# A change to a kernel

A Trainium2 kernel in raw Bass. Each change is traced through the code before it is run; then its result is given, and at the end why.

## The inputs

From the reference program:

~~~python
D_MODEL = 1024
BATCH = 1
SEQ = 128
DEPTH = 2
DEC_BATCH = 1
DEC_SEQ = 512
PAST_LEN = 128
GRID_W = 64
HEAD_DIM = 64
H_A = 6
NA_ROWS = 8
NA_COLS = 16
NA_QCOLS = 16
NA_KCOLS = 32
H_B = 4
DQK_B = 32
DV_B = 64
H_C = 6
KV_C = 2
MIX_WIDTH = H_A * HEAD_DIM + H_B * DV_B + H_C * HEAD_DIM
IN_SIZES = (H_A * HEAD_DIM, H_A * HEAD_DIM, H_A * HEAD_DIM,
            H_B * 2 * DQK_B, H_B * 2 * DQK_B, H_B * DV_B,
            H_C * HEAD_DIM, KV_C * HEAD_DIM, KV_C * HEAD_DIM)
IN_WIDTH = sum(IN_SIZES)
N_KEYS = 128
N_EXPERTS = N_KEYS * N_KEYS
PEER_HEADS = 8
PEER_TOPK = 16
PEER_DQ = 256
PEER_TOK_BLOCK = 128
Q_BLOCK = 128
ROPE_THETA = 10000.0
EPS = 1e-6
kernel_name = "hybrid_dit_prefix_natten_diff_gqa_peer"
_drawn_inputs = setup_inputs
def setup_inputs(seed: int = 0) -> dict:
    key = jax.random.key(seed)
    ks = jax.random.split(key, 24)
    f32 = jnp.float32
    def nrm(k, shape, s=1.0):
        return jax.random.normal(k, shape, f32) * s
    return {
        "x_prompt": nrm(ks[0], (BATCH, SEQ, D_MODEL)),
        "x_sample": nrm(ks[1], (DEC_BATCH, DEC_SEQ, D_MODEL)),
        "cache_a_k": nrm(ks[2], (DEC_BATCH, DEPTH, PAST_LEN, H_A, HEAD_DIM)),
        "cache_a_v": nrm(ks[3], (DEC_BATCH, DEPTH, PAST_LEN, H_A, HEAD_DIM)),
        "cache_b_k": nrm(ks[4], (DEC_BATCH, DEPTH, PAST_LEN, H_B, 2, DQK_B)),
        "cache_b_v": nrm(ks[5], (DEC_BATCH, DEPTH, PAST_LEN, H_B, DV_B)),
        "cache_c_k": nrm(ks[6], (DEC_BATCH, DEPTH, PAST_LEN, KV_C, HEAD_DIM)),
        "cache_c_v": nrm(ks[7], (DEC_BATCH, DEPTH, PAST_LEN, KV_C, HEAD_DIM)),
        "c": nrm(ks[8], (DEC_BATCH, D_MODEL)),
        "c_ctx": nrm(ks[9], (D_MODEL,)),
        "w_mod": nrm(ks[10], (DEPTH, D_MODEL, 6 * D_MODEL), 0.5 * D_MODEL ** -0.5),
        "b_mod": nrm(ks[11], (DEPTH, 6 * D_MODEL), 0.02),
        "norm_g": 1.0 + nrm(ks[12], (DEPTH, 2, D_MODEL), 0.1),
        "w_in": nrm(ks[13], (DEPTH, D_MODEL, IN_WIDTH), D_MODEL ** -0.5),
        "w_out": nrm(ks[14], (DEPTH, MIX_WIDTH, D_MODEL), MIX_WIDTH ** -0.5),
        "na_rpb": nrm(ks[15], (DEPTH, H_A, 2 * NA_ROWS - 1, 2 * NA_COLS - 1), 0.1),
        "diff_lambda": nrm(ks[16], (DEPTH, 4, DQK_B), 0.1),
        "diff_subln": 1.0 + nrm(ks[17], (DEPTH, DV_B), 0.1),
        "gqa_qk_norm": 1.0 + nrm(ks[18], (DEPTH, 2, HEAD_DIM), 0.1),
        "peer_wq": nrm(ks[19], (DEPTH, D_MODEL, PEER_HEADS * PEER_DQ), D_MODEL ** -0.5),
        "peer_keys": nrm(ks[20], (DEPTH, PEER_HEADS, 2, N_KEYS, PEER_DQ // 2), (PEER_DQ // 2) ** -0.5),
        "peer_u": nrm(ks[21], (DEPTH, N_EXPERTS, D_MODEL), D_MODEL ** -0.5),
        "peer_v": nrm(ks[22], (DEPTH, N_EXPERTS, D_MODEL), PEER_HEADS ** -0.5),
        "final_g": 1.0 + nrm(ks[23], (D_MODEL,), 0.1),
    }
def setup_inputs(seed=0):
    import zlib
    import numpy as np
    out = dict(_drawn_inputs(seed))
    spreads = {}
    factors = {'cache_a_k': 3.011,
     'cache_c_k': 6.179,
     'cache_c_v': 5.4,
     'na_rpb': 8.0,
     'diff_lambda': 6.379,
     'diff_subln': 2.975}
    for name, (base, spread) in spreads.items():
        noise = np.random.default_rng([zlib.crc32(name.encode()), seed]).standard_normal(out[name].shape)
        drawn = base * np.exp(spread * noise) if base else spread * noise
        out[name] = jnp.asarray(drawn.astype(out[name].dtype))
    for name, factor in factors.items():
        out[name] = (out[name] * factor).astype(out[name].dtype)
    return out
~~~

## The kernel

This version passes the check below. Parts that the changes do not touch are left out, as marked.

~~~python
import math
from contextlib import ExitStack
import numpy as np
import concourse.bass as bass
from concourse import mybir
F32 = mybir.dt.float32
U32 = mybir.dt.uint32
ALU = mybir.AluOpType
ACT = mybir.ActivationFunctionType
AX_X = mybir.AxisListType.X
P = 128
D = 1024
KC = D // P
L = 2
NLAT, NCTX = 512, 128
TOK = NLAT + NCTX
LT = NLAT // P
NB = TOK // P
GRID_W, ROWS = 64, NLAT // 64
EPS = 1e-6
NEG = -1.0e30
LOWEST = -3.0e38
CQ, CK, BQ, BK, AQ, AK = 0, 3, 4, 6, 8, 11
NQK = 14
VW = 768
NV = VW // P
NWIN = NQK + NV
B_SCALE = 32.0 ** -0.5
COL_SPAN = ((0, 256, 0), (0, 384, 256), (128, 384, 256), (256, 256, 640))
HEADS, TOPK, NK = 8, 16, 128
HC = 2 * HEADS
NE = NK * NK
SLOTS = HEADS * TOPK
NBUF = 6
NDIAG = 4
LEAD = 12
STEP = 2
EXP_SLOT = 106
NMOD = 48
MQ = 4
MW = KC * P // MQ
NCHUNK = NMOD // 8
RING = 4
POSTS = 12
POST = (("norm", 0), ("turn", 4), ("norm", 1), ("turn", 5), ("norm", 2), ("turn", 6), ("norm", 3), ("turn", 7),
        ("turn", 0), ("turn", 1), ("turn", 2), ("turn", 3))
NORM_AT = [s for s, (what, _) in enumerate(POST) if what == "norm"]
NPROB = 8
CONSTS = [("ident", 128), ("ones", 128), ("pairsum", 128), ("rotB", 128), ("rotC", 128),
          ("iota16", 16), ("mask", 112)]
TABLES = [("cosC", 512), ("sinC", 512), ("cosB", 512), ("sinB", 512)]
COLS = [("bmod", L * NMOD), ("gain", L * 2 * KC), ("fgain", KC), ("qkgain", L * 2), ("subln", L)]
def offsets(parts):
    out, at = {}, 0
    for name, n in parts:
        out[name] = at
        at += n
    return out, at
CO, NCONST = offsets(CONSTS)
TO, NTABLE = offsets(TABLES)
FO, NCOLS = offsets(COLS)
# ... lines 62 to 83 left out
def span(m):
    return COL_SPAN[m["t"]][0:2] if m["kind"] == "A" else (0, NLAT)
def width(m):
    return span(m)[1] + NCTX
MAPS, ITEMS, UNITS = attention_plan()
NMAP, NITEM, NUNIT = len(MAPS), len(ITEMS), len(UNITS)
NPAIR = NMAP // 2
A_PAIRS = sum(m["kind"] == "A" for m in MAPS) // 2
A_MAPS = 2 * A_PAIRS
MOD_PAIR = 2
MOD_CYCLE = 5
GELU_C = math.sqrt(2.0 / math.pi)
GELU_S = math.sqrt(0.044715) / GELU_C
BSUM_AT = 33
ROOT_AT = BSUM_AT + 3
O_AT = 5 * 512 + 192
BY_LAST = {it["last"]: i for i, it in enumerate(ITEMS)}
UNIT_BY_LAST = {ITEMS[u["last"]]["last"]: i for i, u in enumerate(UNITS)}
def pair_items(k):
    return [BY_LAST[n] for n in (2 * k, 2 * k + 1) if n in BY_LAST] if 0 <= k < NPAIR else []
def turn_wide(i):
    return width(ITEMS[i]) == TOK
def turn_at(i):
    return 4 * 512 if ITEMS[i]["hh"] == 0 else 5 * 512 + 384 if turn_wide(i) else 6 * 512
def turn_place(i, b):
    return (b + 1) % NB if ITEMS[i]["hh"] and turn_wide(i) else b
def turn_order(items):
    inner = [(i, b) for i in items for b in range(min(width(ITEMS[i]) // P, NB - 1))]
    return inner, [(i, NB - 1) for i in items if turn_wide(i)]
def narrow(k):
    return width(MAPS[2 * k]) <= 512
def score_home(k, x):
    return 2 * x + (k % 2 if narrow(k) else 0)
def score_free(k):
    if k == 0 or (k == 1 and narrow(0) and narrow(1)):
        return None
    return k - 2 if narrow(k) and narrow(k - 1) else k - 1
def pair_unit(k):
    return UNIT_BY_LAST.get(2 * k + 1) if 0 <= k < NPAIR else None
def shares(n, places):
    return [(i + 1) * n // places - i * n // places for i in range(places)]
FRONT_BLOCKS = ([0] * 3 + [2] * 10 + [0] * 13 + [2] * 4 + [0] * 3 + [2] * 8 + [0])
FRONT = len(FRONT_BLOCKS)
PICKS = 39
PARTS = (1, 3, 5, 7)
# ... lines 129 to 131 left out
        parts, held = [], 0
# ... lines 133 to 145 left out
PICK_PAIRS = 10
FRONT_P, FRONT_A = front_parts()
FRONT_FIRST, FRONT_GAP, PICK_FIRST, PICK_GAP = 12, 8, 10, 2.5
DVE_LATER, ACT_LATER = 4, 6
def front_places(l, later):
    at = {}
    if l + 1 < L:
        spots = [FRONT_FIRST + FRONT_GAP * n for n in range(FRONT)]
        spots += [SLOTS * (LT - 1) + PICK_FIRST + int(PICK_GAP * n) for n in range(PICKS)]
    else:
        spots = [FRONT_FIRST + FRONT_GAP * n for n in range(3)]
    for g in spots:
        place = divmod(g + later, SLOTS)
        at[place] = at.get(place, 0) + 1
    return at
ROW_CALLS = [dict(P=[0] * NWIN, A=[0] * PICK_PAIRS + shares(68, NPAIR - PICK_PAIRS), O=shares(23, KC),
                  Q=shares(38, HC)),
             dict(P=shares(28, NWIN), A=shares(60, NPAIR), O=shares(12, KC), Q=shares(29, HC))]
assert all(sum(map(sum, x.values())) == SLOTS + 1 for x in ROW_CALLS)
def ctx_buffers(l):
    phase = [("A" if k < A_PAIRS else "B") if p == "A" else p for p in "PAOQ"
             for k, n in enumerate(ROW_CALLS[l][p]) for _ in range(n)]
    sets = {"P": (0, 1, 2), "A": (0, 1, 2, 3), "B": (0, 1, 2, 3, 4, 5), "O": (0, 1, 2, 3, 4, 5), "Q": (0, 1, 2)}
    buf, before, last = [], [], {}
    for s in range(SLOTS):
        now = set(sets[phase[s]]) & set(sets[phase[max(s - 4, 0)]])
        b = min(sorted(now), key=lambda x: last.get(x, -1))
        buf.append(b)
        before.append(last.get(b))
        last[b] = s
    return buf, before
CTX_BUF = [ctx_buffers(l) for l in range(L)]
MOD_P = {0: (0, 1, 2, 3), 1: (4, 5, 6, 7)}
def project_mods(l, i):
    c, r = divmod(i, 3)
    return [(0, 8 * (c + 2) + j) for j in MOD_P.get(r, ())] if l == 0 and c < 4 else []
def pair_mods(l, k):
    c, r = divmod(k - MOD_PAIR, MOD_CYCLE)
    if l + 1 == L or k < MOD_PAIR or c >= NCHUNK or r > 2:
        return []
    return [(l + 1, 8 * c + j) for j in range(3 * r, min(3 * r + 3, 8))]
def pair_chunk(l, k, r):
    c, x = divmod(k - MOD_PAIR, MOD_CYCLE)
    return c if l + 1 < L and k >= MOD_PAIR and c < NCHUNK and x == r else None
def front_blocks(l):
    blocks = [("cwin", l, i) for i in range(NWIN)] + [("cwout", l, i) for i in range(KC)]
    blocks = iter(blocks + [("cwq", l, i) for i in range(HC)])
    return [[next(blocks) for _ in range(n)] for n in FRONT_BLOCKS] + [[]] * PICKS
# ... lines 194 to 213 left out
BLOCK = block_plan()
ORDER = list(BLOCK)
# ... lines 216 to 233 left out
USE = ctx_uses()
ROOTS = ("norm1", "cn", "bn", "norm2")
EXPS = {"A": 2, "B": 6, "C": 8}
LAST_BLOCK = {"proj": "cwin", "out": "cwout", "q": "cwq"}
MM = {key: n for n, key in enumerate(key for key in USE if key[0] not in LAST_BLOCK)}
def ctx_root(l, what):
    return len(ROOTS) * l + ROOTS.index(what) + 1
def build(nc, a):
    with ExitStack() as ctx:
        def sb(name, shape, dt=F32):
            return ctx.enter_context(nc.sbuf_tensor(name, shape, dt))
        def sem(name):
            return ctx.enter_context(nc.semaphore(name))
        xT = sb("xT", [P, KC, TOK])
        ring = sb("ring", [P, RING, KC, P])
        const = sb("const", [P, NCONST])
        cols = sb("cols", [P, NCOLS])
        modT = sb("modT", [P, L, NMOD, 2])
# ... lines 252 to 259 left out
        WORK = 42112
        work = sb("work", [P, WORK])
        def at(off, *shape):
            n = int(np.prod(shape))
            assert off + n <= WORK
            ap = work[:, off:off + n]
            names = "abcd"[:len(shape)]
            if len(shape) > 1:
                ap = ap.rearrange(f"p ({' '.join(names)}) -> p {' '.join(names)}",
                                  **{x: s for x, s in zip(names, shape)})
            return ap
        Q_AT, K_AT, H_AT, T_AT, O_AT_ = 0, 10240, 19200, 24320, 26880
        R_AT, M_AT, X_AT, TAIL = 30976, 37120, 38144, 41088
# ... lines 273 to 276 left out
        BIAS = K_AT + 1536
# ... lines 278 to 295 left out
        KEYS = act_at + 3 * P
# ... lines 297 to 299 left out
        def pick_space(alt_at, small, rest):
            return dict(alt_at=alt_at, alt=at(alt_at, HC * P), cand=at(alt_at + HC * P, HC * P),
                        top=at(small, HEADS, 2, TOPK), topi=at(small + 256, HEADS * 2 * TOPK).bitcast(U32),
                        topf=at(small + 512, HEADS, 2, TOPK), sel=at(small + 768, P),
                        seli=at(small + 896, P).bitcast(U32), hi=at(rest, P).bitcast(U32),
                        route=at(rest + P, 2, P), gsum=at(rest + 3 * P, 2 * HEADS))
# ... lines 306 to 308 left out
        rows = [at(x, 2 * D) for x in (T_AT, O_AT_, O_AT_ + 2 * D, R_AT, R_AT + 2 * D, R_AT + 4 * D)]
        diag = at(T_AT + 2 * D, NDIAG, P)
        ysum = at(M_AT, D)
# ... lines 312 to 316 left out
        def front_space(h_, qk_, v_, prob_, probT_, o_, keys_, scores_):
            return dict(h=at(h_, KC, P), qk=at(qk_, NQK, P), v=at(v_, VW), prob=at(prob_, KC, P),
                        probT=at(probT_, 6, P), sd=at(probT_, 4 * P), o=at(o_, KC, P), keys=at(keys_, HC, P),
                        scores=at(scores_, HC, P), qT=at(prob_, 2, 4, P), cvar=at(prob_ + 4 * P, 4 * P),
                        bvar=at(h_, 3, 2 * P))
# ... lines 322 to 325 left out
        KEYS_BEFORE = [None] + [LT * l - (l - 1) - 3 for l in range(1, L)]
        psum = ctx.enter_context(nc.psum_tensor("psum", [P, 8, 512], F32))
        flat = psum[:].rearrange("p b n -> p (b n)")
        pair = [psum[:, 2 * i:2 * i + 2, :].rearrange("p b n -> p (b n)") for i in range(3)]
        def mod_home(l, c):
            if l == 0:
                return (3 + c, psum[:, 5, 0:16]) if c < 2 else (5, psum[:, 5, 256:272])
            return 7, psum[:, 7, 256:272]
        def score(k, x):
            return flat[:, 512 * score_home(k, x):512 * score_home(k, x) + TOK]
        def post_out(p):
            return psum[:, 3 + p % 2, :]
        def con(name, p=P):
            return const[0:p, CO[name]:CO[name] + dict(CONSTS)[name]]
        iota4 = con("iota16").unsqueeze(1).unsqueeze(1).to_broadcast([P, 2, TOPK, TOPK])
        def tab(name):
            return table[:, TO[name]:TO[name] + 512]
        def col(name, i):
            return cols[:, FO[name] + i:FO[name] + i + 1]
# ... lines 345 to 425 left out
        def mm(*key):
            if key[0] in LAST_BLOCK:
                return done(LAST_BLOCK[key[0]], key[1], 4 * key[2] + 3)
            return ctx_mm, MM[key] + 1
        def rd(*key):
            return ctx_read[USE[key] % 2], USE[key] // 2 + 1
        def cbank(*key):
            return psum[:, 6 + USE[key] % 2, :]
        def cblocks(*key):
            return cbank(*key).rearrange("p (c t) -> p c t", t=P)
        def exps(l, kind):
            return ctx_exp, 8 * l + EXPS[kind]
        def done(*key):
            return freed[BLOCK[key] % RING], BLOCK[key] // RING + 1
        PROJ = NWIN + HC
        ROOTS_L = 2 + 4
        def roots(l, i):
            return l * ROOTS_L + i + 1
        def row_count(l, m):
            before = l * sum(x % NBUF == m % NBUF for x in range(SLOTS * LT))
            return before + m // NBUF + 1
        ctx_x = xT[:, :, NLAT:TOK]
        N_INPUTS = 4
        def go(front, n):
            for _ in range(n):
                next(front)
        block = ctx.enter_context(nc.Block())
        @block.sync
        def _(sp):
            for dst, src in ((cT[:], a["cT"]), (const[:], a["const"]), (cols[:], a["cols"]),
                             (lam[:], a["lam"].partition_broadcast(P))):
                sp.dma_start(dst, src).then_inc(inputs_in, 16)
            sp.dma_start(xT[:], a["xT"]).then_inc(residual_in, 16)
            def keys_and_values(l):
                C = spaces[l]
                sp.wait_ge(*rd("proj", l, 4))
                sp.wait_ge(ctx_fin, 2 * l + 1)
                for j, (ch, n) in enumerate(((CK, 1), (BK, 2), (AK, 3))):
                    sp.dma_start(a["out_kT"][l, :, (0, 1, 3)[j]:(0, 1, 3)[j] + n],
                                 C["qk"][:, ch:ch + n, :]).then_inc(kv_stored, 16)
                sp.dma_start(a["out_v"][l], C["v"]).then_inc(kv_stored, 16)
                if l:
                    sp.wait_ge(expert_ready, (LT - 1) * (l - 1) + 1)
                sp.dma_start(C["keys"], a["keysT"][l]).then_inc(ctx_keys_in, 16)
# ... lines 470 to 484 left out
        def _(pe):
            def take(*key):
                n = BLOCK[key]
                pe.wait_ge(landed[n % RING], 16 * (n // RING + 1))
                return ring[:, n % RING]
            def release(last, *key):
                last.then_inc(freed[BLOCK[key] % RING], 1)
            def mod_tile(l, j):
                c, k = j // KC, j % KC
                w = take("mod", l, j).rearrange("p c m -> p (c m)")
                if k == 0 and NCHUNK * l + c >= 2:
                    pe.wait_ge(mod_read, NCHUNK * l + c)
                for x in range(MQ):
                    last = pe.matmul(psum[32 * x:32 * x + 2, mod_home(l, c)[0], 0:MW], cT[:, k, :],
                                     w[:, MW * x:MW * x + MW], start=(k == 0), stop=(k == KC - 1))
                release(last, "mod", l, j)
            def mod_turn(l, c):
                pe.wait_ge(mod_row, NCHUNK * l + c + 1)
                if NCHUNK * l + c:
                    pe.wait_ge(mod_read, NCHUNK * l + c)
                out = mod_home(l, c)[1]
                for i in range(KC):
                    last = pe.transpose(out[:, 2 * i:2 * i + 2], mrow[0:2, i * P:(i + 1) * P],
                                        const[0:2, CO["ident"]:CO["ident"] + 2])
                last.then_inc(mod_turned, 1)
            def square_sum(ni, c):
                pe.wait_ge(sq_ready, KC * ni + c + 1)
                pe.matmul(psum[:, 2, :], con("ones"), sq[:, c % 2, :], start=(c == 0),
                          stop=(c == KC - 1)).then_inc(sum_step, 1)
            def norm(ni):
                for c in range(KC - 1 if ni % 2 else 0, KC):
                    square_sum(ni, c)
            def opening():
                for c in range(KC):
                    square_sum(0, c)
                    for j in (2 * c, 2 * c + 1):
                        mod_tile(0, j)
                    if c == 5:
                        mod_turn(0, 0)
                mod_turn(0, 1)
            def post(l, p):
                what, ch = POST[p]
                if p >= 2:
                    pe.wait_ge(post_fin, POSTS * l + p - 1)
                if what == "norm":
                    pe.wait_ge(c_sq, 4 * l + ch + 1)
                    pe.matmul(psum[:, 2, :], con("pairsum"), sq[:, ch % 2, :], start=True,
                              stop=True).then_inc(post_mm, 1)
                else:
                    pe.wait_ge(proj_evac, PROJ * l + ch + 1)
                    rot = con("rotC" if ch < BQ else "rotB")
                    pe.matmul(post_out(p), rot, qk[:, ch, :], start=True, stop=True).then_inc(post_mm, 1)
# ... lines 537 to 562 left out
            def attention(l, front):
# ... lines 564 to 566 left out
                for k in range(NPAIR + 2):
# ... lines 568 to 586 left out
                    if u is not None:
# ... lines 588 to 593 left out
                        for b in range(nb):
                            for hh in range(2):
                                vs = slice(it["vcol"] - 64 + 64 * hh, it["vcol"] + 64 * hh)
                                v = vc[:, vs] if b == nb - 1 else vN[:, span(it)[0] // P + b, vs]
                                last = pe.matmul(flat[64 * hh:64 * hh + 64, O_AT:O_AT + P], v,
# ... lines 599 to 607 left out
                    for i, b in inner + outer:
                        if (i, b) in outer[:1] and u is not None:
                            pe.wait_ge(o_evac, NUNIT * l + u + 1)
                        at_ = turn_at(i) + turn_place(i, b) * P
                        first, end = ITEMS[i]["first"], ITEMS[i]["last"]
                        for n in range(first, end + 1):
                            last = pe.matmul(flat[:, at_:at_ + P], prob[:, n % NPROB, b * P:(b + 1) * P],
                                             shares_[:, n % 4, :], start=(n == first), stop=(n == end))
                        if b == width(ITEMS[i]) // P - 1:
# ... lines 617 to 621 left out
                    if BSUM_AT <= k < BSUM_AT + 2:
                        b = k - BSUM_AT
                        pe.wait_ge(b_sq, 2 * l + b + 1)
                        if b:
                            pe.wait_ge(bn_var, 2 * l + b)
                        pe.matmul(psum[:, 7, :], con("pairsum"), bsq[:, b, :], start=True, stop=True).then_inc(bn_mm, 1)
                    if l == 0 and k < NPAIR:
                        go(front, FRONT_A[k])
            def out_projection(l):
                pe.wait_ge(o_evac, NUNIT * (l + 1))
                pe.wait_ge(bn_fin, 2 * (l + 1))
                for c in range(KC):
                    if c >= 2:
                        pe.wait_ge(wout_added, KC * l + c - 1)
                    w = take("wout", l, c)
                    for k in range(KC):
                        last = pe.matmul(psum[:, c % 2, :], w[:, k, :], oT[:, k, :], start=(k == 0), stop=(k == KC - 1))
                    release(last, "wout", l, c)
                    if c >= 1:
                        square_sum(2 * l + 1, c - 1)
            def queries(l):
                for s in range(HC + 1):
                    if s < HC:
                        if s >= 2:
                            pe.wait_ge(proj_evac, PROJ * l + NWIN + s - 1)
                        w = take("wq", l, s)
                        for k in range(KC):
                            if s == 0:
                                pe.wait_ge(h_done, KC * (2 * l + 1) + k + 1)
                            last = pe.matmul(psum[:, s % 2, :], w[:, k, :], h[:, k, :], start=(k == 0), stop=(k == KC - 1))
                        release(last, "wq", l, s)
                    if s >= 1:
                        r = s - 1
                        if r == 0:
                            pe.wait_ge(keys_in, 16 * (l + 1))
                        pe.wait_ge(proj_evac, PROJ * l + NWIN + r + 1)
                        if r >= 2:
                            pe.wait_ge(scores_in, HC * l + r - 1)
                        for t in range(LT):
                            last = pe.matmul(psum[:, 2 + r % 2, t * P:(t + 1) * P], qTb[:, r % 2, t * P:(t + 1) * P],
                                             keys[:, r, :], start=True, stop=True)
                        last.then_inc(keyscore, 1)
            def turn_rows(l, t):
                if t:
                    pe.wait_ge(dot_done, SLOTS * (LT * l + t))
                for c in range(KC):
                    last = pe.transpose(pair[0][:, c * P:(c + 1) * P], h[:, c, t * P:(t + 1) * P], con("ident"))
                last.then_inc(h_turned, 1)
            def turn_sum(l, t):
                pe.wait_ge(sum_out, LT * l + t + 1)
                for c in range(KC):
                    last = pe.transpose(pair[1 + t % 2][:, c * P:(c + 1) * P], ysum[:, c * P:(c + 1) * P], con("ident"))
                last.then_inc(sum_turned, 1)
            def experts(l, front):
                places = front_places(l, 0)
                pe.wait_ge(scores_in, HC * (l + 1))
                turn_rows(l, 0)
                for t in range(LT):
                    out = pair[1 + t % 2]
                    if t >= 2:
                        pe.wait_ge(y_added, LT * l + t - 1)
                    for s in range(SLOTS):
                        n = SLOTS * (LT * l + t) + s
                        if s == 4 and t > 0:
                            turn_sum(l, t - 1)
                        if s == SLOTS - 2 and t + 1 < LT:
                            turn_rows(l, t + 1)
                        pe.wait_ge(diag_done, n + 1)
                        for half in range(2):
                            cols_ = slice(512 * half, 512 * half + 512)
                            last = pe.matmul(out[:, cols_], diag[:, n % NDIAG, :],
                                             rows[(SLOTS * t + s) % NBUF][:, D + 512 * half:D + 512 * half + 512],
                                             start=(s == 0), stop=(s == SLOTS - 1))
                        last.then_inc(row_used, 1)
                        go(front, places.get((t, s), 0))
                turn_sum(l, LT - 1)
            def begin(*key):
                u = USE[key]
                if u >= 2:
                    pe.wait_ge(ctx_read[u % 2], u // 2)
                return cbank(*key)
            def ctx_square_sum(l, i):
                out = begin("sq", l, i)
                pe.wait_ge(ctx_sq, ctx_root(l, ROOTS[3 * i]))
                for c in range(KC):
                    last = pe.matmul(out[:, 0:P], con("ones"), spaces[l]["prob"][:, c, :], start=(c == 0),
                                     stop=(c == KC - 1))
                last.then_inc(ctx_mm, 1)
            def ctx_block(out, what, l, i, x, turned=False):
                w = take(what, l, i)
                for k in range(KC):
                    one, two = (x[:, k, :], w[:, k, :]) if turned else (w[:, k, :], x[:, k, :])
                    last = pe.matmul(out, one, two, start=(k == 0), stop=(k == KC - 1))
                release(last, what, l, i)
            def ctx_scores(l, kind, i, q0, k0, kp, kn, chunks):
                out = begin("s" + kind, l, i)
                C = spaces[l]
                for ch in range(chunks):
                    last = pe.matmul(out[:, ch * P:(ch + 1) * P], C["qk"][kp:kp + kn, q0 + ch, :],
                                     C["qk"][kp:kp + kn, CK if kind == "C" else k0 + ch, :], start=True, stop=True)
                last.then_inc(ctx_mm, 1)
            def ctx_turns(l, kind, maps):
                for hh in range(2):
                    out = begin("t" + kind, l, hh)
                    for j, m in enumerate(maps[hh]):
                        last = pe.transpose(out[:, j * P:(j + 1) * P], spaces[l]["prob"][:, m, :], con("ident"))
                    last.then_inc(ctx_mm, 1)
            def ctx_values(l, kind, chunks, vcol):
                out = begin("v" + kind, l, 0)
                pe.wait_ge(*rd("t" + kind, l, 0))
                pe.wait_ge(*rd("t" + kind, l, 1))
                for hh in range(2):
                    for ch in range(chunks):
                        at_ = vcol(ch, hh)
                        last = pe.matmul(out[64 * hh:64 * hh + 64, ch * P:(ch + 1) * P], spaces[l]["v"][:, at_:at_ + 64],
                                         spaces[l]["probT"][:, 3 * hh + ch, :], start=True, stop=True)
                last.then_inc(ctx_mm, 1)
            def ctx_keyscores(l, u):
                out = begin("ks", l, u)
                pe.wait_ge(*rd("q", l, u))
                if u == 0:
                    pe.wait_ge(ctx_keys_in, 16 * (l + 1))
                for j in range(4):
                    last = pe.matmul(out[:, j * P:(j + 1) * P], spaces[l]["qT"][:, u % 2, j, :],
                                     spaces[l]["keys"][:, 4 * u + j, :], start=True, stop=True)
                last.then_inc(ctx_mm, 1)
            def ctx_front(l):
                if l:
                    pe.wait_ge(ctx_added, SLOTS * l)
                    for half in range(2):
                        out = begin("sum", l, half)
                        for c in range(4):
                            i = 4 * half + c
                            last = pe.transpose(out[:, c * P:(c + 1) * P], csum[:, i * P:(i + 1) * P], con("ident"))
                        last.then_inc(ctx_mm, 1)
                yield
# ... lines 758 to 762 left out
                C = spaces[l]
                pe.wait_ge(ctx_h, 2 * l + 1)
                for g in range(5):
                    if g == 2:
                        out = begin("cn", l, 0)
                        pe.wait_ge(ctx_sq, ctx_root(l, "cn"))
                        pe.matmul(out, con("pairsum"), C["prob"][:, 0:4, :], start=True, stop=True).then_inc(ctx_mm, 1)
                    out = begin("proj", l, g)
                    for j in range(4):
# ... lines 772 to 801 left out
                pe.wait_ge(ctx_sq, ctx_root(l, "bn"))
                pe.matmul(out[:, 0:2 * P], con("pairsum"), C["bvar"][:, 0, :], start=True, stop=True).then_inc(ctx_mm, 1)
                yield
                yield
# ... lines 806 to 857 left out
        def _(act):
# ... lines 859 to 862 left out
            def mod_copy(l, c):
                act.wait_ge(*done("mod", l, KC * c + KC - 1))
                if NCHUNK * l + c:
                    act.wait_ge(mod_turned, NCHUNK * l + c)
                for x in range(MQ):
                    last = act.activation(mrow[0:2, MW * x:MW * x + MW],
                                          psum[32 * x:32 * x + 2, mod_home(l, c)[0], 0:MW], ACT.Copy)
                last.then_inc(mod_row, 1)
            def square(ni, c):
                if c >= 2:
                    act.wait_ge(sum_step, KC * ni + c - 1)
                act.activation(sq[:, c % 2, :], xT[:, c, 0:NLAT], ACT.Square).then_inc(sq_ready, 1)
            def norm(ni):
                if ni == 0:
# ... lines 877 to 886 left out
                if ni < 2 * L:
                    l, m = ni // 2, 3 * KC * (ni % 2)
                    for c in range(KC):
                        act.wait_ge(y_mult, KC * ni + c + 1)
                        act.activation(h[:, c, :], h[:, c, :], ACT.Identity, bias=modT[:, l, m + c, 0:1],
                                       scale=modT[:, l, m + KC + c, 0:1]).then_inc(h_done, 1)
            def root(l, i):
                act.wait_ge(var_ready, roots(l, i))
                act.activation(var, var, ACT.Sqrt).then_inc(sd_ready, 1)
# ... lines 896 to 962 left out
            def out_projection(l, slots):
                for c in range(KC):
                    act.wait_ge(wout_added, KC * l + c + 1)
                    square(2 * l + 1, c)
                    go(slots, ROW_CALLS[l]["O"][c])
# ... lines 968 to 981 left out
            def softmax_exp(l, t):
                act.wait_ge(sub_ready, LT * l + t + 1)
                act.activation(lat_pick["sel"], lat_pick["sel"], ACT.Exp).then_inc(gexp_ready, 1)
            def sum_copy(l, t):
                act.wait_ge(row_used, SLOTS * (LT * l + t + 1))
                if t > 0:
                    act.wait_ge(sum_turned, LT * l + t)
                act.activation(ysum, pair[1 + t % 2], ACT.Copy).then_inc(sum_out, 1)
            def experts(l, front):
                places = front_places(l, ACT_LATER)
                softmax_exp(l, 0)
                for t in range(LT):
                    for s in range(0, SLOTS, 2):
                        n = SLOTS * (LT * l + t) + s
                        if s == 4 and t > 0:
                            sum_copy(l, t - 1)
                        if s == EXP_SLOT and t + 1 < LT:
                            softmax_exp(l, t + 1)
                        act.wait_ge(dot_done, n + 2)
                        act.activation(act_out[:, s:s + 2], act_in[:, s:s + 2], ACT.Gelu_apprx_tanh).then_inc(gelu_done, 1)
                        act.wait_ge(gelu_done, n // 2 + 1)
                        for k in range(2):
                            act.activation(coef[:, s + k:s + k + 1], act_out[:, s + k:s + k + 1], ACT.Copy,
                                           scale=weight[:, t % 2, s + k:s + k + 1]).then_inc(coef_done, 1)
                        for k in range(2):
                            act.wait_ge(coef_done, n + k + 1)
                            if n + k >= NDIAG:
                                act.wait_ge(row_used, n + k - NDIAG + 1)
                            act.activation(diag[:, (n + k) % NDIAG, :], con("ident"), ACT.Copy,
                                           scale=coef[:, s + k:s + k + 1]).then_inc(diag_done, 1)
                        go(front, places.get((t, s), 0) + places.get((t, s + 1), 0))
                sum_copy(l, LT - 1)
# ... lines 1014 to 1027 left out
            def ctx_copy(out, key, scale=1.0, lo=0, n=None, last=True):
                n = int(np.prod(out.shape[1:])) if n is None else n
                act.wait_ge(*mm(*key))
                src = cbank(*key)[:, lo:lo + n]
                if len(out.shape) == 3:
                    src = src.rearrange("p (c t) -> p c t", t=P)
                ins = act.activation(out, src, ACT.Copy, scale=scale)
                if last:
                    ins.then_inc(rd(*key)[0], 1)
            def ctx_exps(l, kind, i, n):
                C = spaces[l]
                act.wait_ge(*rd("s" + kind, l, i))
                maps = C["prob"][:, n * i:n * i + n, :]
                act.activation(maps, maps, ACT.Exp).then_inc(ctx_exp, 1)
            def ctx_square(l, what, out, x):
                act.activation(out, x, ACT.Square).then_inc(ctx_sq, 1)
            def ctx_sqrt(l, what, key, x):
                act.wait_ge(*rd(*key))
                act.activation(x, x, ACT.Sqrt).then_inc(ctx_sd, 1)
            def ctx_front(l):
                C = spaces[l]
# ... lines 1049 to 1141 left out
            def ctx_key_copy(l, u):
                if l and u == 0:
                    act.wait_ge(expert_ready, (LT - 1) * (l - 1) + 2)
                ctx_copy(spaces[l]["scores"][:, 4 * u:4 * u + 4, :], ("ks", l, u))
# ... lines 1146 to 1158 left out
        def _(dve):
            links, pick_links = [0], [0]
            def link(ins):
                links[0] += 1
                ins.then_inc(dve_chain, 1)
                dve.wait_ge(dve_chain, links[0])
            def pick_link(ins):
                pick_links[0] += 1
                ins.then_inc(pick_chain, 1)
                dve.wait_ge(pick_chain, pick_links[0])
# ... lines 1169 to 1172 left out
            link(dve.tensor_tensor(lprod[:], lam[:, :, 0:4:2, :], lam[:, :, 1:4:2, :], ALU.mult))
            dve.tensor_reduce(lsum[:], lprod[:], AX_X, ALU.add).then_inc(lam_sum, 1)
            dve.wait_ge(lam_exp, 1)
            link(dve.tensor_tensor(nlam[:], lsum[:, :, 1], lsum[:, :, 0], ALU.subtract))
            for l in range(L):
                init = 0.8 - 0.6 * math.exp(-0.3 * l)
                dve.tensor_scalar(nlam[:, l:l + 1], nlam[:, l:l + 1], -init, None, ALU.add).then_inc(lam_ready, 1)
                dve.tensor_scalar(col("qkgain", 2 * l), col("qkgain", 2 * l), 0.125, None, ALU.mult)
                link(dve.tensor_scalar(col("subln", l), col("subln", l), 1.0 - init, None, ALU.mult))
            def mod_add(l, c):
                dve.wait_ge(mod_turned, NCHUNK * l + c + 1)
                out = modT[:, l, KC * c:KC * c + KC, :]
                b = cols[:, FO["bmod"] + NMOD * l + KC * c:FO["bmod"] + NMOD * l + KC * c + KC]
                dve.tensor_tensor(out, mod_home(l, c)[1].rearrange("p (i s) -> p i s", s=2),
                                  b.unsqueeze(2).to_broadcast([P, KC, 2]), ALU.add).then_inc(mod_read, 1)
                if c in (1, 4):
                    gcol = FO["gain"] + KC * (2 * l + c // 3)
                    dve.wait_ge(mod_read, NCHUNK * l + c + 1)
                    link(dve.scalar_tensor_tensor(out, out, 1.0, cols[:, gcol:gcol + KC].unsqueeze(2).to_broadcast(
                        [P, KC, 2]), ALU.add, ALU.mult))
            def root(l, i, ps, n):
                dve.tensor_scalar(var, ps, 1.0 / n, EPS, ALU.mult, ALU.add).then_inc(var_ready, 1)
                dve.wait_ge(sd_ready, roots(l, i))
                link(dve.reciprocal(rs, var))
            def norm(ni):
                l, half = ni // 2, ni % 2
                dve.wait_ge(sum_step, KC * (ni + 1))
                if ni == 0:
                    dve.tensor_scalar(var, psum[:, 2, :], 1.0 / D, EPS, ALU.mult, ALU.add).then_inc(var_ready, 1)
                    mod_add(0, 0)
                    dve.wait_ge(sd_ready, 1)
# ... lines 1204 to 1213 left out
                for c in range(KC):
                    dve.tensor_tensor(h[:, c, :], xT[:, c, 0:NLAT], rs, ALU.mult).then_inc(y_mult, 1)
            def project(l, front, slots):
                for i in range(NWIN):
                    if l == 0:
                        go(front, sum(FRONT_P[i][:-1]))
                    if i >= 5:
                        posts(l, (i - 5,) if i < 17 else ())
                    if l == 0 and i % 3 == 2 and i // 3 < 4:
                        mod_add(0, 2 + i // 3)
                    if l == 0:
                        go(front, FRONT_P[i][-1])
                    go(slots, ROW_CALLS[l]["P"][i])
            def posts(l, ps):
                for p in ps:
# ... lines 1229 to 1234 left out
                    else:
# ... lines 1236 to 1241 left out
                        link(dve.tensor_tensor(x, x, tab("cos" + kind), ALU.mult))
                        dve.tensor_tensor(x, x, rot_out, ALU.add).then_inc(post_fin, 1)
            def attention(l, front, slots):
                dve.wait_ge(bias_ready, 6 * (l + 1))
# ... lines 1246 to 1264 left out
                        dve.tensor_scalar(shares_[:, n % 4, :], con("ident"), stat[:, 2, s:s + 1],
                                          nlam[:, l:l + 1] if second else 1.0, ALU.mult, ALU.mult).then_inc(share_set, 1)
# ... lines 1267 to 1272 left out
            def extras(l, k):
                if pair_chunk(l, k, 4) is not None:
                    mod_add(l + 1, pair_chunk(l, k, 4))
                if BSUM_AT < k <= BSUM_AT + 2:
                    b = k - BSUM_AT - 1
                    dve.wait_ge(bn_mm, 2 * l + b + 1)
                    dve.tensor_scalar(bsq[:, b, :], psum[:, 7, :], 1.0 / 64, EPS, ALU.mult, ALU.add).then_inc(bn_var, 1)
                if ROOT_AT < k <= ROOT_AT + 4:
                    i = k - ROOT_AT - 1
# ... lines 1282 to 1288 left out
            def out_projection(l, slots):
                for c in range(KC):
                    dve.wait_ge(*done("wout", l, c))
                    x = xT[:, c, 0:NLAT]
                    dve.scalar_tensor_tensor(x, psum[:, c % 2, :], modT[:, l, 2 * KC + c, 0:1], x, ALU.mult,
                                             ALU.add).then_inc(wout_added, 1)
                    go(slots, ROW_CALLS[l]["O"][c])
            def queries(l, slots):
                for s in range(HC + 2):
                    if s >= 2:
                        dve.wait_ge(scores_in, HC * l + s - 1)
                        first_keys(s - 2)
                        if s % 2:
                            first_head((s - 3) // 2)
                    if s < HC:
                        go(slots, ROW_CALLS[l]["Q"][s])
            alt, cand, top, topi, topf, sel, seli, hi, route, gsum = (
                lat_pick[x] for x in "alt cand top topi topf sel seli hi route gsum".split())
            def first_keys(r):
                src, spare = scores[:, 0, r, :], alt[:, r * P:(r + 1) * P]
                vals = top.rearrange("p h c k -> p (h c) k")[:, r, :]
                idx = topi[:, r * TOPK:(r + 1) * TOPK]
                link(dve.max(vals[:, 0:8], src))
                dve.max_index(idx[:, 0:8], vals[:, 0:8], src)
                link(dve.match_replace(spare, vals[:, 0:8], src, LOWEST))
                link(dve.max(vals[:, 8:16], spare))
                last = dve.max_index(idx[:, 8:16], vals[:, 8:16], spare)
                if r % 2:
                    link(last)
            def first_head(h_):
# ... lines 1319 to 1340 left out
                dve.scalar_tensor_tensor(expert[:, 0, slots], route[:, 0, slots], float(NK), route[:, 1, slots],
                                         ALU.mult, ALU.add).then_inc(first_ready, 1)
            def topk(src, spare, vals, idx, n):
                for r in range(n):
# ... lines 1345 to 1364 left out
            def choose(S, src, out, sub, ready):
# ... lines 1366 to 1372 left out
                pick_link(dve.tensor_tensor(c4, top[:, :, 0, :].unsqueeze(3).to_broadcast([P, HEADS, TOPK, TOPK]),
                                            top[:, :, 1, :].unsqueeze(2).to_broadcast([P, HEADS, TOPK, TOPK]), ALU.add))
                yield
                dve.tensor_copy(S["topf"].rearrange("p h c k -> p (h c k)"), S["topi"])
# ... lines 1377 to 1389 left out
                pick_link(dve.tensor_copy(route[:, 1, :], S["seli"]))
                for half, buf in ((0, alt), (1, cand)):
                    eq = buf.rearrange("p (s a) -> p s a", a=TOPK)
                    last = dve.tensor_tensor(eq, route[:, half, :].unsqueeze(2).to_broadcast([P, P, TOPK]),
                                             con("iota16").unsqueeze(1).to_broadcast([P, P, TOPK]), ALU.is_equal)
                    yield
                pick_link(last)
                for half, buf in ((0, alt), (1, cand)):
                    eq = buf.rearrange("p (h s a) -> p h s a", h=HEADS, a=TOPK)
                    last = dve.tensor_tensor(eq, eq, S["topf"][:, :, half, :].unsqueeze(2).to_broadcast(
                        [P, HEADS, TOPK, TOPK]), ALU.mult)
                    yield
                pick_link(last)
                for half, buf in ((0, alt), (1, cand)):
                    last = dve.tensor_reduce(route[:, half, :], buf.rearrange("p (s a) -> p s a", a=TOPK), AX_X,
                                             ALU.add)
                    yield
                pick_link(last)
                dve.scalar_tensor_tensor(out, route[:, 0, :], float(NK), route[:, 1, :], ALU.mult,
                                         ALU.add).then_inc(ready, 1)
            def first_weights(l):
                s2 = sel.rearrange("p (h k) -> p h k", h=HEADS)
                link(dve.tensor_copy(gsum[:, 0:HEADS], s2[:, :, 0]))
                dve.tensor_tensor(s2, s2, gsum[:, 0:HEADS].unsqueeze(2).to_broadcast([P, HEADS, TOPK]),
                                  ALU.subtract).then_inc(sub_ready, 1)
                slot_weights(lat_pick, weight[:, 0, :], gexp_ready, LT * l + 1)
            def slot_weights(S, out, ready, count):
                s2 = S["sel"].rearrange("p (h k) -> p h k", h=HEADS)
                g = S["gsum"][:, 0:HEADS]
                dve.wait_ge(ready, count)
                link(dve.tensor_reduce(g, s2, AX_X, ALU.add))
                link(dve.reciprocal(g, g))
                return dve.tensor_tensor(out.rearrange("p (h k) -> p h k", h=HEADS), s2,
                                         g.unsqueeze(2).to_broadcast([P, HEADS, TOPK]), ALU.mult)
            def experts(l, front):
                done_ = [0]
                places = front_places(l, DVE_LATER)
                def dots(t, n):
                    for s in range(done_[0], min(done_[0] + n, SLOTS)):
                        i = SLOTS * (LT * l + t) + s
                        if s == 0:
                            dve.wait_ge(h_turned, LT * l + t + 1)
                        m = SLOTS * t + s
                        dve.wait_ge(row_in[m % NBUF], 16 * row_count(l, m))
                        u = rows[m % NBUF][:, 0:D]
                        dve.scalar_tensor_tensor(u, u, 1.0, pair[0], ALU.mult, ALU.mult,
                                                 accum_out=act_in[:, s:s + 1]).then_inc(dot_done, 1)
                        go(front, places.get((t, s), 0))
                    done_[0] = min(done_[0] + n, SLOTS)
                def residual(t):
                    dve.wait_ge(sum_turned, LT * l + t + 1)
                    for c in range(KC):
                        x = xT[:, c, t * P:(t + 1) * P]
                        last = dve.scalar_tensor_tensor(x, pair[1 + t % 2][:, c * P:(c + 1) * P],
                                                        modT[:, l, 5 * KC + c, 0:1], x, ALU.mult, ALU.add)
                    last.then_inc(y_added, 1)
                first_weights(l)
                for t in range(LT):
                    done_[0] = 0
                    if t > 0:
                        dots(t, LEAD)
                        residual(t - 1)
                    if t + 1 < LT:
                        for _ in choose(lat_pick, scores[:, t + 1], expert[:, (t + 1) % 2, :], sub_ready, expert_ready):
                            dots(t, STEP)
                        while done_[0] < EXP_SLOT + 4:
                            dots(t, STEP)
                        slot_weights(lat_pick, weight[:, (t + 1) % 2, :], gexp_ready, LT * l + t + 2)
                    dots(t, SLOTS)
                residual(LT - 1)
            def ctx_slots(l):
                def add(s):
                    v = crows[CTX_BUF[l][0][s]][:, D:2 * D]
                    dve.wait_ge(ctx_coef, SLOTS * l + s + 1)
                    if s == 0:
                        last = dve.tensor_scalar(csum, v, ccoef[:, 0:1], None, ALU.mult)
                    else:
                        dve.wait_ge(ctx_added, SLOTS * l + s)
                        last = dve.scalar_tensor_tensor(csum, v, ccoef[:, s:s + 1], csum, ALU.mult, ALU.add)
                    last.then_inc(ctx_added, 1)
                for s in range(SLOTS):
                    if s:
                        add(s - 1)
                    b = CTX_BUF[l][0][s]
                    ctx_loads[b] += 16
                    dve.wait_ge(ctx_row_in[b], ctx_loads[b])
                    u = crows[b][:, 0:D]
                    dve.scalar_tensor_tensor(u, u, GELU_C, xrow, ALU.mult, ALU.mult,
                                             accum_out=cact_in[:, s:s + 1]).then_inc(ctx_dot, 1)
                    yield
                add(SLOTS - 1)
                yield
            ctx_loads = [0] * NBUF
            def ctx_add(l, key, col_of, first):
                dve.wait_ge(*mm(*key))
                for j in range(4):
                    x = ctx_x[:, first + j, :]
                    last = dve.scalar_tensor_tensor(x, cblocks(*key)[:, j, :], modT[:, l, col_of + first + j, 1:2], x,
                                                    ALU.mult, ALU.add)
                last.then_inc(rd(*key)[0], 1)
            def ctx_var(out, key, n, w):
                dve.wait_ge(*mm(*key))
                dve.tensor_scalar(out, cbank(*key)[:, 0:w], 1.0 / n, EPS, ALU.mult, ALU.add).then_inc(rd(*key)[0], 1)
            def ctx_affine(l, what, m):
                C = spaces[l]
# ... lines 1495 to 1498 left out
                if l == L:
# ... lines 1500 to 1502 left out
                    return
                link(dve.tensor_tensor(C["h"], C["h"], modT[:, l, m + KC:m + 2 * KC, 1:2].to_broadcast([P, KC, P]),
                                       ALU.mult))
                dve.tensor_tensor(C["h"], C["h"], modT[:, l, m:m + KC, 1:2].to_broadcast([P, KC, P]),
                                  ALU.add).then_inc(ctx_h, 1)
            def ctx_top(l, kind, i, n):
                C = spaces[l]
                key = ("s" + kind, l, i)
                dve.wait_ge(*mm(*key))
                ps, best = cblocks(*key)[:, 0:n, :], cstat[:, 0, n * i:n * i + n]
                link(dve.tensor_reduce(best, ps, AX_X, ALU.max))
                dve.tensor_tensor(C["prob"][:, n * i:n * i + n, :], ps, best.unsqueeze(2).to_broadcast([P, n, P]),
                                  ALU.subtract).then_inc(rd(*key)[0], 1)
            def ctx_share(l, kind, n):
                C = spaces[l]
                maps, inv = C["prob"][:, 0:n, :], cstat[:, 2, 0:n]
                dve.wait_ge(*exps(l, kind))
                link(dve.tensor_reduce(cstat[:, 1, 0:n], maps, AX_X, ALU.add))
                link(dve.reciprocal(inv, cstat[:, 1, 0:n]))
                if kind == "B":
# ... lines 1523 to 1530 left out
            def ctx_front(l):
                C = spaces[l]
# ... lines 1533 to 1617 left out
        def _(pool):
# ... lines 1619 to 1637 left out
            def gather(l):
                pool.wait_ge(keyscore, HC * (l + 1))
                for t in range(LT):
                    if t > 0:
                        pool.wait_ge(expert_ready, (LT - 1) * l + t)
                    for s in range(SLOTS):
# ... lines 1644 to 1648 left out
                        if m >= NBUF:
                            pool.wait_ge(row_used, SLOTS * LT * l + m - NBUF + 1)
                        pool.indirect_dma_start(
                            rows[m % NBUF], None, a[f"expert{l}"],
                            bass.IndirectOffsetOnAxis(expert[:, t % 2, s:s + 1], 0)).then_inc(row_in[m % NBUF], 16)
            pool.wait_ge(inputs_in, 16 * N_INPUTS)
            for l in range(L):
# ... lines 1656 to 1669 left out
                for hd in range(6):
                    b = bias[:, hd].rearrange("p (c r) -> p c r", r=ROWS)
                    pool.tensor_tensor(b, b, con("mask").unsqueeze(2).to_broadcast([P, 112, ROWS]),
                                       ALU.add).then_inc(bias_ready, 1)
                for i in range(NWIN):
                    calls += ROW_CALLS[l]["P"][i]
# ... lines 1676 to 1691 left out
def bias_columns():
    q0 = np.repeat([0, 16, 48], [32, 48, 32])
    kcol = np.concatenate([np.arange(32), np.arange(48), 32 + np.arange(32)])
    return q0[None, :] + np.arange(P)[:, None] // ROWS, kcol[None, :]
def by_column(x):
    return x.reshape(ROWS, GRID_W, D).transpose(1, 0, 2).reshape(NLAT, D)
def by_row(x):
    return x.reshape(GRID_W, ROWS, D).transpose(1, 0, 2).reshape(NLAT, D)
def constants():
# ... lines 1701 to 1713 left out
    c["iota16"] = np.tile(np.arange(16), (P, 1))
# ... lines 1715 to 1717 left out
    tok = np.arange(NLAT)
# ... lines 1719 to 1729 left out
def blocks(w):
    K, M = w.shape
    return w.reshape(K // P, P, M // P, P).transpose(2, 1, 0, 3)
def chunked(v):
    v = v.reshape(*v.shape[:-1], -1, P)
    return np.moveaxis(v, -1, 0)
C_PAIRS = [0, 3, 1, 4, 2, 5]
def kernel(x_prompt, x_sample, cache_a_k, cache_a_v, cache_b_k, cache_b_v, cache_c_k, cache_c_v, c, c_ctx,
# ... lines 1738 to 1757 left out
    rows = np.concatenate([np.arange(640), 640 + pairs])
# ... lines 1759 to 1765 left out
    dr = np.tile(np.arange(ROWS), 112)[None, :] - np.arange(P)[:, None] % ROWS + ROWS - 1
# ... lines 1767 to 1775 left out
    for name, v_ in ins.items():
        arrays[name + "_dram"] = np.ascontiguousarray(v_)
        args[name] = nc.dram_tensor(name + "_dram", v_.shape, F32, kind="ExternalInput").ap()
    for name, shape in outs.items():
        args[name] = nc.dram_tensor(name, shape, F32, kind="ExternalOutput").ap()
# ... lines 1781 to 1790 left out
~~~

## The check

Each version is built for the chip and then run in the instruction-level simulator with its race detector on. The run must end, and the outputs must be finite and agree with the reference within bounds. A version can fail by a data race, a semaphore race, a deadlock, NaN or inf, wrong values, a read of memory that it has not written, or a refusal by the build. The simulator fills memory that was never written with NaN and refuses most reads of bytes that still belong to an earlier tile. The race detector takes semaphore waits and drains, with what follows from them, as order. Queue order serves between TensorE's matmuls and transposes, except in the row-tile case below; on another engine it does not order a compute instruction's write after an earlier compute instruction's read, whatever the distance. It also counts as data races, when nothing orders them, two engines on one PSUM bank and 32-partition quadrant, reads included; two matmuls from different row tiles of one tiling mode into one bank and quadrant; and two Pool instructions in which different Q7 cores both read or both write the same 16 partitions, the cores being counted from each operand's start partition. A wait on an engine's compute instruction covers its earlier compute instructions. Most reads of SBUF or PSUM bytes last written under another tensor's name are refused, padding included.

## Change 1, to the kernel above

~~~diff
--- before.py
+++ after.py
@@ -10,6 +10,7 @@
 AX_X = mybir.AxisListType.X
 P = 128
 D = 1024
+HP = P // 2
 KC = D // P
 L = 2
 NLAT, NCTX = 512, 128
@@ -669,8 +670,16 @@
                 last.then_inc(h_turned, 1)
             def turn_sum(l, t):
                 pe.wait_ge(sum_out, LT * l + t + 1)
+                out = pair[1 + t % 2]
                 for c in range(KC):
-                    last = pe.transpose(pair[1 + t % 2][:, c * P:(c + 1) * P], ysum[:, c * P:(c + 1) * P], con("ident"))
+                    block = slice(c * P, (c + 1) * P)
+                    if c < KC // 2:
+                        last = pe.transpose(out[:, block], ysum[:, block], con("ident"))
+                    else:
+                        for x in range(2):
+                            held = slice(HP * (1 - x), HP * (2 - x))
+                            ident = const[held, CO["ident"] + HP * (1 - x):CO["ident"] + HP * (2 - x)]
+                            last = pe.transpose(out[:, c * P + HP * x:c * P + HP * x + HP], ysum[held, block], ident)
                 last.then_inc(sum_turned, 1)
             def experts(l, front):
                 places = front_places(l, 0)
@@ -689,9 +698,11 @@
                         pe.wait_ge(diag_done, n + 1)
                         for half in range(2):
                             cols_ = slice(512 * half, 512 * half + 512)
-                            last = pe.matmul(out[:, cols_], diag[:, n % NDIAG, :],
-                                             rows[(SLOTS * t + s) % NBUF][:, D + 512 * half:D + 512 * half + 512],
-                                             start=(s == 0), stop=(s == SLOTS - 1))
+                            for x in range(2):
+                                tok, to = slice(HP * x, HP * x + HP), HP * (x ^ half)
+                                last = pe.matmul(out[to:to + HP, cols_], diag[tok, n % NDIAG, tok],
+                                                 rows[(SLOTS * t + s) % NBUF][tok, D + 512 * half:D + 512 * half + 512],
+                                                 start=(s == 0), stop=(s == SLOTS - 1))
                         last.then_inc(row_used, 1)
                         go(front, places.get((t, s), 0))
                 turn_sum(l, LT - 1)
~~~

### Trace

1. The diff, hunk by hunk.
 - Hunk 1 adds `HP = P // 2`, that is 64. No buffer is touched.
 - Hunk 2 alters `turn_sum`. For c = 0..3 the 128x128 transpose stays. For c = 4..7 it becomes two transposes, each of 64 partitions of `ysum` by 128 columns, into 64 columns of `out`. It touches `ysum`, the `ident` part of `const`, and `pair[1 + t % 2]` (banks 2,3 or 4,5). The semaphores stay `sum_out` and `sum_turned`.
 - Hunk 3 alters the expert accumulation. Each half's one 128x128 matmul becomes two 64x64 matmuls with `to = HP * (x ^ half)`. It touches `diag`, `rows`, the same PSUM pair and `row_used`.

2. Hunk 3, shapes and places. `tok` is 0:64 for x = 0 and 64:128 for x = 1. The stationary operand is `diag[tok, n % NDIAG, tok]`, a 64x64 diagonal block. The moving operand is `rows[...][tok, 512 columns]`, one bank of output. The four matmuls of one slot are:
 - half 0, x 0: rows 0-63 into partitions 0-63 of the first bank;
 - half 0, x 1: rows 64-127 into partitions 64-127 of the first bank;
 - half 1, x 0: rows 0-63 into partitions 64-127 of the second bank;
 - half 1, x 1: rows 64-127 into partitions 0-63 of the second bank.
 All starts are 0 or 64, which are legal tile positions by the Trainium skill (TensorE page: row from the operands' start partition, column from the output's). The dropped off-diagonal blocks held zeros times finite rows, so the products kept are the same ones.

3. Do two row tiles meet in one bank and quadrant in hunk 3? In the first bank, quadrants 0-1 are written only by row tile 0 and quadrants 2-3 only by row tile 64. In the second bank it is the reverse. Slot s = 0, s = 64 and s = 127 use the same assignment, since `to` does not depend on s. Each accumulation chain therefore stays in one row tile, where queue order serves. The line `to = ... HP * (x ^ half)` closes the question.

4. Flags. At s = 0 each of the four matmuls has `start=True`. The Trainium skill (PSUM page) says the first matmul clears bits over the bank times the quadrants it writes. With 64 partitions that is exactly two quadrants, and the four regions are disjoint, so no start clears another group's bits. The later 127 slots add.

5. Does `row_used` still cover all reads? `last` is now half 1, x 1, so one increment per slot remains. The count is unchanged: n + 1 after slot n. ACT's `row_used, n + k - NDIAG + 1` and Pool's `row_used, SLOTS * LT * l + m - NBUF + 1` wait on the fourth matmul. A wait on an engine's compute instruction covers its earlier compute instructions, the three other tiles included. `diag` and `rows` reuse is in order.

6. Layout handed on. After `row_used` reaches `SLOTS * (LT * l + t + 1)`, ACT's `act.activation(ysum, pair[1 + t % 2], ACT.Copy)` copies all 128 partitions. In `ysum`, columns 0-511 hold tokens in natural order. Columns 512-1023 hold tokens 0-63 on partitions 64-127 and tokens 64-127 on partitions 0-63. All bytes were written: 64 + 64 partitions in each bank.

7. Hunk 2, values. For x = 0, `held` is 64:128 and `ident` is `const[64:128, CO+64:CO+128]`, the identity's lower diagonal block. The output columns are `c*P .. c*P+64`, for tokens 0-63, which is where step 6 puts them. For x = 1, `held` is 0:64 with the upper block, into columns `c*P+64 .. c*P+128`. The unswapping is right, and `residual` then reads features on partitions and tokens on columns as before. A wrong-values suspicion closes here.

8. Hunk 2, ordering against other engines. PE waits `sum_out` at LT*l + t + 1, after ACT has read the pair and written `ysum`. `sum_turned` is still one increment on the last transpose, so DVE's `residual` and ACT's next `sum_copy` keep their counts. The next matmuls into this pair, two blocks later, wait on `y_added`. These hold.

9. Hunk 2, ordering inside TensorE. Is one bank and quadrant written by two row tiles? For t = 1, s = 4, `turn_sum(l, 0)` uses `pair[1]`, banks 2 and 3. For c = 4, `c*P` is 512, the start of bank 3.
 - x = 0: K is 64, from partitions 64-127, so row tile 64. The input `[64, 128]` gives 128 output partitions, 64 columns: all four quadrants of bank 3, columns 0-63.
 - x = 1: K is 64, from partitions 0-63, so row tile 0. Output is all four quadrants of bank 3, columns 64-127.
 Both have the same shape, 64 rows by 128 columns, hence one tiling mode. Their columns are disjoint, but the rule is by bank and quadrant.

10. Does anything order the two? The loop over x has no wait, and the only increment is `last.then_inc(sum_turned, 1)` after the c loop. `pe.wait_ge(sum_out, ...)` stands before all of them. Queue order is all there is, and it does not serve across row tiles of one tiling mode. The Trainium skill's PSUM page says two TensorE writes from different row tiles of one tiling mode into one bank and quadrant raise the collision, and its TensorE page shows such tiles starting about 4 ns apart. The pattern repeats for c = 4..7, also between x = 1 of one c and x = 0 of the next. At c = 7 it is columns 384-447 against 448-511 of the same bank.

11. Remaining places. The full-height transposes c = 0..3 write the other bank (bank 2) alone. `ident` is filled by the opening `const` load and read under the same name. The left-out part of `gather` does not bear on the finding. No buffer grows.

12. Weighing. Hunk 3 keeps each bank and quadrant to one row tile and is sound. Hunk 2 computes the right numbers but sends row tiles 64 and 0 back to back into all quadrants of one bank, unordered on every schedule. It is met first at layer 0, t = 1, s = 4. The forecast is a data race in PSUM, reported for the paired transposes in `turn_sum`.

Verdict before the run: it fails with a data race (chance of passing: 5 in 100).

### Result

The version failed with a data race.

~~~text
PsumBankConflict: PSUM bank conflict (core 0): PE WRITE(psum) and the earlier PE WRITE(psum) both use PSUM bank 3, partitions 0-31, and nothing orders them: the earlier instruction is PE instruction #3056 and engine PE is only synchronized with PE instructions through #3035. PSUM collision: two Tensor Engine matmuls from different row tiles (stationary operands at SBUF partitions 64 and 0, tiling mode 64x128) write the same PSUM bank quadrant (partitions 0-127 and 0-127) without ordering. The PE array runs different row tiles of one tiling mode concurrently; on trn2 this is NRT error 1004 (PSUM_COLLISION) at 4 or more fp32 columns per matmul and silently wrong sums at 1-2 columns.
Prior Instruction I-4466 :  PE Matmult out=[dt.float32@psum_set+1536:[[4096, 128], [1, 64]]] in=[dt.float32@const_set+49216:[[768, 64], [1, 64]], dt.float32@work_set+2732800:[[42112, 64], [1, 128]]] start_tensor_calc=True stop_tensor_calc=True is_transpose=True tile_size=(64, 128) tile_position=(64, 0) 
Current Instruction I-4467 :  PE Matmult out=[dt.float32@psum_set+1600:[[4096, 128], [1, 64]]] in=[dt.float32@const_set:[[768, 64], [1, 64]], dt.float32@work_set+37632:[[42112, 64], [1, 128]]] start_tensor_calc=True stop_tensor_calc=True is_transpose=True tile_size=(64, 128) tile_position=(0, 0) 
~~~

## Trying a fix

Steps 9 and 10 found it. Instructions I-4466 and I-4467 are x = 0 and x = 1 at c = 4: stationary `ysum[held, block]` from partitions 64 and 0, mode 64x128, bank 3. A repair must put both writes in one row tile; full-height `ysum` does so without waits.

~~~diff
--- before.py
+++ after.py
@@ -678,7 +678,7 @@
                     else:
                         for x in range(2):
-                            held = slice(HP * (1 - x), HP * (2 - x))
-                            ident = const[held, CO["ident"] + HP * (1 - x):CO["ident"] + HP * (2 - x)]
-                            last = pe.transpose(out[:, c * P + HP * x:c * P + HP * x + HP], ysum[held, block], ident)
+                            ident = const[:, CO["ident"] + HP * (1 - x):CO["ident"] + HP * (2 - x)]
+                            last = pe.matmul(out[:, c * P + HP * x:c * P + HP * x + HP], ysum[:, block], ident,
+                                             start=True, stop=True)
                 last.then_inc(sum_turned, 1)
             def experts(l, front):
~~~

All 128 partitions of `ysum` are now stationary, so every write of `turn_sum` uses the full array height and queue order serves. For x = 0 the identity columns 64-127 select partitions 64-127, which hold tokens 0-63; x = 1 selects the rest, so the unswap stands. Each output has one nonzero term and the other rows are finite. The counts of `sum_turned` do not change. The remaining risks are fp32 rounding in the ordinary matmul and a fault hidden so far in the 64x64 expert tiles; both look small. Chance of passing: 88 in 100.

The patched version passed the check.

The run confirms the forecast: values agree with the unswapping left in `turn_sum`, and no hidden fault showed; the patched version was not run on a chip. The patch cures the fault and adds no wait. It gives up the half-height transposes of `turn_sum`, while the swapped 64x64 matmuls in `experts` stay. One row tile is not the only repair, though the try says that it must be: a wait between the two row tiles, or outputs in different banks, would also keep the rule. Full transposes in `turn_sum` with swapped column halves in `residual` would also keep all the writes in one row tile.

## Why change 1 failed

The rule comes from the message and the Trainium skill's PSUM page: two TensorE writes from different row tiles of one tiling mode must not share a bank and quadrant unordered. Before the change each block of `turn_sum` was one transpose of all 128 rows of `ysum`, so queue order served.

A chip would be harmed (not run here): the skill page and the message give error 1004 at 4 or more columns, and each half-height transpose writes 64.

The trace in hindsight. The forecast was right, and steps 9 and 10 decided it. Step 3's doubt, whether the 64x64 matmuls collide, is settled for the checker by the patched version, which keeps them. Step 7's unswapping was cut off at its first pair in the failing version, so its values were never compared there; the swapped layout of step 6 is supported by the patched version, which undoes the same swap with the same halves of the identity's columns and agrees with the reference. No second fault was named. Step 11 sets aside the left-out part of `gather`; nothing in the finding rests on it.

To carry over. When a TensorE matmul or transpose is split by contraction rows, list for each piece its row tile and the bank and quadrants it writes; disjoint columns do not separate two row tiles, but for this checker disjoint quadrants or banks do, and so does a wait that orders the later write after the earlier one.
